# Stage order inside the software-pipelined loops of the attention and mLSTM mixers

A Trainium2 kernel in Tile, reviewed for correctness before it was run.

## The reference

~~~python
import math
import jax
import jax.numpy as jnp
from jax import lax
import numpy as np
D_MODEL = 1024
BATCH = 1
SEQ = 1024
DEPTH = 2
MIX_W = 256
N_BRANCH = 4
GM_CHUNK = 128
GM_GROUPS = 4
GM_GD = MIX_W // GM_GROUPS
ATT_HEADS = 4
ATT_HD = MIX_W // ATT_HEADS
DIL_PATTERNS = ((128, 1), (512, 4), (2048, 16))
ATT_BLOCK = 64
REL_BUCKETS = 32
REL_MAX_DIST = 1024
ML_HEADS = 4
ML_HD = MIX_W // ML_HEADS
ML_CHUNK = 64
ML_CONV = 3
POOL_WINDOWS = (2, 4, 8, 16)
POOL_GD = MIX_W // len(POOL_WINDOWS)
N_EXPERTS = 16
EXPERT_FF = 1024
EC_FACTOR = 2
DEEPNORM_ALPHA = (2 * DEPTH) ** 0.25
DEEPNORM_BETA = (8 * DEPTH) ** -0.25
LN_EPS = 1e-5
IN_SIZES = (MIX_W, MIX_W,
            3 * MIX_W,
            4 * MIX_W,
            2 * ML_HEADS, 2 * ML_HEADS,
            MIX_W,
            N_BRANCH * D_MODEL)
N_IN = 10 * MIX_W + 4 * ML_HEADS + N_BRANCH * D_MODEL
kernel_name = 'hybrid_gated_mixers_ec_moe_encoder'
def _standardize(x):
    xf = x.astype(jnp.float32)
    mu = jnp.mean(xf, axis=-1, keepdims=True)
    var = jnp.mean(jnp.square(xf - mu), axis=-1, keepdims=True)
    return (xf - mu) * lax.rsqrt(var + LN_EPS)
def layer_norm(x, g, b):
    return (_standardize(x) * g + b).astype(x.dtype)
def gmlp_spatial_gate(u, v, ln_g, ws, bs):
    B, S, _ = u.shape
    vn = (_standardize(v) * ln_g).astype(v.dtype)
    vc = vn.reshape(B, S // GM_CHUNK, GM_CHUNK, GM_GROUPS, GM_GD)
    mixed = jnp.einsum('gpq,bcqgd->bcpgd', ws, vc) + jnp.transpose(bs)[None, None, :, :, None]
    return u * mixed.reshape(B, S, MIX_W)
def t5_bucket(rel):
    half = REL_BUCKETS // 2
    max_exact = half // 2
    ret = jnp.where(rel > 0, half, 0)
    n = jnp.abs(rel)
    nf = jnp.maximum(n, 1).astype(jnp.float32)
    large = max_exact + (jnp.log(nf / max_exact) / math.log(REL_MAX_DIST / max_exact)
                         * (half - max_exact)).astype(jnp.int32)
    large = jnp.minimum(large, half - 1)
    return ret + jnp.where(n < max_exact, n, large)
def dilated_window_attention(q, k, v, rel_bias, window, dil):
    B, S, H, Dh = q.shape
    side = (window // 2) // dil
    L = S // dil
    nb = -(-L // ATT_BLOCK)
    Lp = nb * ATT_BLOCK
    def to_blocks(t):
        t = t.reshape(B, L, dil, H, Dh).transpose(0, 2, 3, 1, 4)
        t = jnp.pad(t, ((0, 0), (0, 0), (0, 0), (0, Lp - L), (0, 0)))
        return t.reshape(B, dil, H, nb, ATT_BLOCK, Dh)
    def band(t):
        tp = jnp.pad(t, ((0, 0), (0, 0), (0, 0), (1, 1), (0, 0), (0, 0)))
        return jnp.concatenate([tp[:, :, :, :-2], tp[:, :, :, 1:-1], tp[:, :, :, 2:]], axis=4)
    qb = to_blocks(q)
    kw = band(to_blocks(k))
    vw = band(to_blocks(v))
    rel_local = jnp.arange(3 * ATT_BLOCK)[None, :] - ATT_BLOCK - jnp.arange(ATT_BLOCK)[:, None]
    bias = jnp.transpose(rel_bias[t5_bucket(dil * rel_local)], (2, 0, 1))
    kpos = (jnp.arange(nb)[:, None] - 1) * ATT_BLOCK + jnp.arange(3 * ATT_BLOCK)[None, :]
    valid = (jnp.abs(rel_local) <= side)[None] & ((kpos >= 0) & (kpos < L))[:, None, :]
    logits = (jnp.einsum('brhnqd,brhnkd->brhnqk', qb, kw).astype(jnp.float32) * ATT_HD ** -0.5
              + bias[:, None].astype(jnp.float32))
    logits = jnp.where(valid, logits, -1e30)
    lse = jax.nn.logsumexp(logits, axis=-1)
    p = jnp.exp(logits - lse[..., None])
    o = jnp.einsum('brhnqk,brhnkd->brhnqd', p.astype(v.dtype), vw)
    o = o.reshape(B, dil, H, Lp, Dh)[:, :, :, :L].transpose(0, 3, 1, 2, 4).reshape(B, S, H, Dh)
    lse = lse.reshape(B, dil, H, Lp)[..., :L].transpose(0, 3, 1, 2).reshape(B, S, H)
    return o, lse
def dilated_mixture_attention(q, k, v, rel_bias):
    outs, lses = [], []
    for window, dil in DIL_PATTERNS:
        o, l = dilated_window_attention(q, k, v, rel_bias, window, dil)
        outs.append(o)
        lses.append(l)
    wts = jax.nn.softmax(jnp.stack(lses, axis=0), axis=0)
    return jnp.einsum('pbsh,pbshd->bshd', wts.astype(q.dtype), jnp.stack(outs, axis=0))
def depthwise_conv(x, w):
    K, C = w.shape
    pad = K // 2
    return lax.conv_general_dilated(x, w[:, None, :], window_strides=(1,),
                                    padding=[(pad, K - 1 - pad)],
                                    dimension_numbers=('NWC', 'WIO', 'NWC'),
                                    feature_group_count=C)
def mlstm_scan(q, k, v, li, lf):
    B, H, S, Dh = q.shape
    nc = S // ML_CHUNK
    def chunks(t):
        return jnp.moveaxis(t.reshape(B, H, nc, ML_CHUNK, *t.shape[3:]), 2, 0)
    tri = jnp.tril(jnp.ones((ML_CHUNK, ML_CHUNK), dtype=bool))
    def step(carry, inp):
        C, n, m = carry
        qc, kc, vc, lic, lfc = inp
        b = jnp.cumsum(lfc, axis=-1)
        D = jnp.where(tri, b[..., :, None] - b[..., None, :] + lic[..., None, :], -jnp.inf)
        m_inter = b + m[..., None]
        m_t = jnp.maximum(jnp.max(D, axis=-1), m_inter)
        inter_w = jnp.exp(m_inter - m_t)
        s = jnp.einsum('bhtd,bhsd->bhts', qc, kc) * jnp.exp(D - m_t[..., None])
        num = (jnp.einsum('bhts,bhsd->bhtd', s, vc)
               + inter_w[..., None] * jnp.einsum('bhvk,bhtk->bhtv', C, qc))
        den = jnp.sum(s, axis=-1) + inter_w * jnp.einsum('bhk,bhtk->bht', n, qc)
        h = num / jnp.maximum(jnp.abs(den), jnp.exp(-m_t))[..., None]
        g = b[..., -1]
        w_s = g[..., None] - b + lic
        m_new = jnp.maximum(g + m, jnp.max(w_s, axis=-1))
        decay = jnp.exp(g + m - m_new)
        ws = jnp.exp(w_s - m_new[..., None])
        C = decay[..., None, None] * C + jnp.einsum('bhs,bhsv,bhsk->bhvk', ws, vc, kc)
        n = decay[..., None] * n + jnp.einsum('bhs,bhsk->bhk', ws, kc)
        return (C, n, m_new), h
    init = (jnp.zeros((B, H, Dh, Dh), jnp.float32), jnp.zeros((B, H, Dh), jnp.float32),
            jnp.zeros((B, H), jnp.float32))
    _, hs = lax.scan(step, init, (chunks(q), chunks(k), chunks(v), chunks(li), chunks(lf)))
    return jnp.moveaxis(hs, 0, 2).reshape(B, H, S, Dh)
def bidirectional_mlstm(q, k, v, li, lf):
    flip = lambda t: jnp.flip(t, axis=2)
    fwd = mlstm_scan(q, k, v, li[0], lf[0])
    bwd = flip(mlstm_scan(flip(q), flip(k), flip(v), flip(li[1]), flip(lf[1])))
    return fwd + bwd
def head_norm(h, g):
    B, H, S, Dh = h.shape
    mu = jnp.mean(h, axis=-1, keepdims=True)
    var = jnp.mean(jnp.square(h - mu), axis=-1, keepdims=True)
    hn = (h - mu) * lax.rsqrt(var + LN_EPS)
    return hn.transpose(0, 2, 1, 3).reshape(B, S, H * Dh) * g
def pool_mixer(xd, pool_w, pool_scale):
    B, S, _ = xd.shape
    xg = xd.reshape(B, S, len(POOL_WINDOWS), POOL_GD).astype(jnp.float32)
    cs = jnp.pad(jnp.cumsum(xg, axis=1), ((0, 0), (1, 0), (0, 0), (0, 0)))
    pos = jnp.arange(S)
    outs = []
    for gi, win in enumerate(POOL_WINDOWS):
        lo = jnp.clip(pos - win // 2, 0, S)
        hi = jnp.clip(pos + win // 2, 0, S)
        cg = cs[:, :, gi]
        mean = (cg[:, hi] - cg[:, lo]) / (hi - lo).astype(jnp.float32)[None, :, None]
        outs.append(mean - xg[:, :, gi])
    pooled = jnp.stack(outs, axis=2).astype(xd.dtype)
    mixed = jnp.einsum('bsgi,gio->bsgo', pooled, pool_w)
    return mixed.reshape(B, S, MIX_W) * pool_scale
def mixer_sublayer(x, w_in, b_in, gm_ln_g, gm_ws, gm_bs, rel_bias, ml_conv, ml_fbias,
                   ml_norm_g, pool_w, pool_scale, w_branch, w_out):
    B, S, _ = x.shape
    h = jnp.einsum('bsd,dn->bsn', x, w_in) + b_in
    split_points = np.cumsum(IN_SIZES)[:-1].tolist()
    a_u, a_v, b_qkv, c_qkvo, c_ig, c_fg, d_x, gate_raw = jnp.split(h, split_points, axis=-1)
    y_a = gmlp_spatial_gate(jax.nn.gelu(a_u), jax.nn.gelu(a_v), gm_ln_g, gm_ws, gm_bs)
    qkv = b_qkv.reshape(B, S, 3, ATT_HEADS, ATT_HD)
    y_b = dilated_mixture_attention(qkv[:, :, 0], qkv[:, :, 1], qkv[:, :, 2], rel_bias)
    y_b = y_b.reshape(B, S, MIX_W)
    c_qk = jax.nn.silu(depthwise_conv(c_qkvo[..., :2 * MIX_W], ml_conv))
    heads = lambda t: t.reshape(B, S, ML_HEADS, ML_HD).transpose(0, 2, 1, 3).astype(jnp.float32)
    c_q = heads(c_qk[..., :MIX_W])
    c_k = heads(c_qk[..., MIX_W:]) * ML_HD ** -0.5
    c_v = heads(c_qkvo[..., 2 * MIX_W:3 * MIX_W])
    c_o = c_qkvo[..., 3 * MIX_W:]
    li = c_ig.reshape(B, S, 2, ML_HEADS).astype(jnp.float32).transpose(2, 0, 3, 1)
    lf = jax.nn.log_sigmoid(c_fg.reshape(B, S, 2, ML_HEADS).astype(jnp.float32)
                            + ml_fbias).transpose(2, 0, 3, 1)
    y_c = head_norm(bidirectional_mlstm(c_q, c_k, c_v, li, lf), ml_norm_g)
    y_c = (jax.nn.sigmoid(c_o.astype(jnp.float32)) * y_c).astype(x.dtype)
    y_d = pool_mixer(d_x, pool_w, pool_scale)
    ys = jnp.stack([y_a, y_b.astype(x.dtype), y_c, y_d.astype(x.dtype)], axis=2)
    proj = jnp.einsum('bsnc,ncd->bsnd', ys, w_branch)
    gates = jax.nn.sigmoid(gate_raw.reshape(B, S, N_BRANCH, D_MODEL))
    merged = jnp.einsum('bsnd,bsnd->bsd', gates, proj)
    return jnp.einsum('bsd,de->bse', merged, w_out)
def expert_choice_ffn(x, w_router, w1, w3, w2):
    B, T, D = x.shape
    cap = EC_FACTOR * T // N_EXPERTS
    aff = jax.nn.softmax(jnp.einsum('btd,de->bte', x, w_router).astype(jnp.float32), axis=-1)
    gate, idx = lax.top_k(jnp.swapaxes(aff, 1, 2), cap)
    xs = jax.vmap(lambda xb, ib: xb[ib])(x, idx)
    hid = jax.nn.silu(jnp.einsum('becd,edf->becf', xs, w1)) * jnp.einsum('becd,edf->becf', xs, w3)
    ye = jnp.einsum('becf,efd->becd', hid, w2) * gate[..., None].astype(x.dtype)
    scatter = lambda yb, ib: jnp.zeros((T, D), yb.dtype).at[ib.reshape(-1)].add(yb.reshape(-1, D))
    return jax.vmap(scatter)(ye, idx)
def setup_inputs(seed: int = 0) -> dict:
    key = jax.random.key(seed)
    ks = jax.random.split(key, 24)
    nrm = lambda k, shape, scale: jax.random.normal(k, shape, jnp.float32) * scale
    L = DEPTH
    return {
        'x': nrm(ks[0], (BATCH, SEQ, D_MODEL), 1.0),
        'w_in': nrm(ks[1], (L, D_MODEL, N_IN), D_MODEL ** -0.5),
        'b_in': nrm(ks[2], (L, N_IN), 0.02),
        'gm_ln_g': 1.0 + nrm(ks[3], (L, MIX_W), 0.02),
        'gm_ws': nrm(ks[4], (L, GM_GROUPS, GM_CHUNK, GM_CHUNK), GM_CHUNK ** -0.5),
        'gm_bs': 1.0 + nrm(ks[5], (L, GM_GROUPS, GM_CHUNK), 0.02),
        'rel_bias': nrm(ks[6], (REL_BUCKETS, ATT_HEADS), 0.3),
        'ml_conv': nrm(ks[7], (L, ML_CONV, 2 * MIX_W), ML_CONV ** -0.5),
        'ml_fbias': jnp.linspace(3.0, 6.0, ML_HEADS, dtype=jnp.float32) + nrm(ks[8], (L, 2, ML_HEADS), 0.1),
        'ml_norm_g': 1.0 + nrm(ks[9], (L, MIX_W), 0.02),
        'pool_w': nrm(ks[10], (L, len(POOL_WINDOWS), POOL_GD, POOL_GD), POOL_GD ** -0.5),
        'pool_scale': 1.0 + nrm(ks[11], (L, MIX_W), 0.02),
        'w_branch': nrm(ks[12], (L, N_BRANCH, MIX_W, D_MODEL), MIX_W ** -0.5),
        'w_out': nrm(ks[13], (L, D_MODEL, D_MODEL), D_MODEL ** -0.5 * DEEPNORM_BETA),
        'ln1_g': 1.0 + nrm(ks[14], (L, D_MODEL), 0.02),
        'ln1_b': nrm(ks[15], (L, D_MODEL), 0.02),
        'w_router': nrm(ks[16], (L, D_MODEL, N_EXPERTS), D_MODEL ** -0.5),
        'w_e1': nrm(ks[17], (L, N_EXPERTS, D_MODEL, EXPERT_FF), D_MODEL ** -0.5),
        'w_e3': nrm(ks[18], (L, N_EXPERTS, D_MODEL, EXPERT_FF), D_MODEL ** -0.5),
        'w_e2': nrm(ks[19], (L, N_EXPERTS, EXPERT_FF, D_MODEL), EXPERT_FF ** -0.5 * DEEPNORM_BETA),
        'ln2_g': 1.0 + nrm(ks[20], (L, D_MODEL), 0.02),
        'ln2_b': nrm(ks[21], (L, D_MODEL), 0.02),
    }
def reference(x, w_in, b_in, gm_ln_g, gm_ws, gm_bs, rel_bias, ml_conv, ml_fbias, ml_norm_g,
              pool_w, pool_scale, w_branch, w_out, ln1_g, ln1_b, w_router, w_e1, w_e3, w_e2,
              ln2_g, ln2_b):
    for l in range(DEPTH):
        mix = mixer_sublayer(x, w_in[l], b_in[l], gm_ln_g[l], gm_ws[l], gm_bs[l], rel_bias,
                             ml_conv[l], ml_fbias[l], ml_norm_g[l], pool_w[l], pool_scale[l],
                             w_branch[l], w_out[l])
        x = layer_norm(DEEPNORM_ALPHA * x + mix, ln1_g[l], ln1_b[l])
        ffn = expert_choice_ffn(x, w_router[l], w_e1[l], w_e3[l], w_e2[l])
        x = layer_norm(DEEPNORM_ALPHA * x + ffn, ln2_g[l], ln2_b[l])
    return x
_first_inputs = setup_inputs
def setup_inputs(seed=0):
    import zlib
    import numpy as np
    out = dict(_first_inputs(seed))
    spreads = {}
    factors = {'gm_ln_g': 8.0, 'gm_bs': 8.0, 'rel_bias': 6.208, 'ml_norm_g': 8.0, 'pool_scale': 8.0}
    for name, (base, spread) in spreads.items():
        noise = np.random.default_rng([zlib.crc32(name.encode()), seed]).standard_normal(out[name].shape)
        drawn = base * np.exp(spread * noise) if base else spread * noise
        out[name] = jnp.asarray(drawn.astype(out[name].dtype))
    for name, factor in factors.items():
        out[name] = (out[name] * factor).astype(out[name].dtype)
    return out
_narrow_inputs = setup_inputs
def setup_inputs(seed=0):
    out = dict(_narrow_inputs(seed))
    wider = {'gm_ln_g': 4.68, 'gm_bs': 4.07, 'ml_norm_g': 5.0, 'pool_scale': 3.13}
    for name, times in wider.items():
        mean = out[name].mean()
        out[name] = (mean + times * (out[name] - mean)).astype(out[name].dtype)
    return out
_drawn_inputs = setup_inputs
def setup_inputs(seed=0):
    import zlib
    import numpy as np
    out = dict(_drawn_inputs(seed))
    spreads = {}
    factors = {}
    for name, (base, spread) in spreads.items():
        noise = np.random.default_rng([zlib.crc32(name.encode()), seed]).standard_normal(out[name].shape)
        drawn = base * np.exp(spread * noise) if base else spread * noise
        out[name] = jnp.asarray(drawn.astype(out[name].dtype))
    for name, factor in factors.items():
        out[name] = (out[name] * factor).astype(out[name].dtype)
    return out
~~~

## The kernel before

This version passed the check below.

Parts that the change does not touch are left out, as marked.

~~~python
import math
from contextlib import ExitStack
import numpy as np
import concourse.bass as bass
import concourse.tile as tile
from concourse import mybir
from concourse._compat import with_exitstack
F32 = mybir.dt.float32
F32R = mybir.dt.float32r
BF = mybir.dt.bfloat16
I32 = mybir.dt.int32
AF = mybir.ActivationFunctionType
OP = mybir.AluOpType
AX = mybir.AxisListType
DEPTH = 2
S = 1024
D = 1024
MW = 256
NE = 16
CAP = 128
N_IN = 6672
ALPHA = float((2 * DEPTH) ** 0.25)
EPS = 1e-5
NEG = -1e30
RTW = 896
# ... lines 26 to 36 left out
C_ID, C_MF, C_MB, C_J, C_P, C_INV, C_EDGE = 0, 128, 256, 384, 392, 393, 395
NCONST = C_EDGE + 32
WHOLE_K = 3
# ... lines 40 to 126 left out
def tile_encoder_trunk(ctx: ExitStack, tc: tile.TileContext, I, out, dbg=None, depth=DEPTH):
    nc = tc.nc
    sp = ctx.enter_context(tc.tile_pool(name="slots", bufs=45))
    io = ctx.enter_context(tc.tile_pool(name="io", bufs=1))
    hp_ = ctx.enter_context(tc.tile_pool(name="half", bufs=3))
    cp = ctx.enter_context(tc.tile_pool(name="const", bufs=1))
    sm = ctx.enter_context(tc.tile_pool(name="small", bufs=2))
    ps = ctx.enter_context(tc.tile_pool(name="psum", bufs=8, space=bass.MemoryType.PSUM))
    dp = ctx.enter_context(tc.tile_pool(name="dram", bufs=1, space=bass.MemoryType.DRAM))
    ctx.enter_context(tc.manual_schedule())
    def slot(shape, dtype=F32, name="s"):
        return sp.tile(shape, dtype, tag="S", name=name)
    def half(shape, dtype=F32, name="h"):
        return hp_.tile(shape, dtype, tag="H", name=name)
    def bank(name="pt"):
        return ps.tile([128, 512], F32, tag="P", name=name)
    def dram(shape, name):
        return dp.tile(shape, F32, name=name)
    W = Weights(nc, slot)
    cst = cp.tile([128, NCONST], F32, name="cst")
# ... lines 147 to 149 left out
    ones = cp.tile([128, 128], F32, name="ones")
    nc.gpsimd.memset(ones, 1.0)
    mhalf = cp.tile([128, 32], F32, name="mhalf")
    nc.gpsimd.memset(mhalf, -0.5)
    tri_b = cp.tile([128, 128], BF, name="tri_b")
    iota_b = cp.tile([128, 128], BF, name="iota_b")
    ones_b = cp.tile([128, 128], BF, name="ones_b")
    nc.gpsimd.memset(ones_b, 1.0)
    aux = cp.tile([128, 8, NE, 5], BF, name="aux")
    pw_bd = cp.tile([128, 2, 128], F32, name="pw_bd")
# ... lines 160 to 167 left out
    def toeplitz():
        t5 = slot([33, RTW], F32, "t5")
        nc.gpsimd.dma_start(t5, I["t5"])
        rb = cp.tile([33, 4], F32, name="rb")
# ... lines 172 to 185 left out
    RT = dram([4, 128, RTW], "RT")
    GD = [dram([4, 8, 128, S], f"GD{l}") for l in range(depth)]
    YT = [[dram([2, 128, S], f"YT{l}_{n}") for n in range(4)] for l in range(depth)]
    VD = [dram([S, MW], f"VD{l}") for l in range(depth)]
    QK = [[dram([128, 2, S], f"QK{l}_{i}") for i in range(2)] for l in range(depth)]
    CO = [dram([128, 8, MW], f"CO{l}") for l in range(depth)]
    RD = [dram([16, 2, 2, 128], f"RD{l}") for l in range(depth)]
    AN = [dram([S, 8], f"AN{l}") for l in range(depth)]
    BN = [dram([S, 8], f"BN{l}") for l in range(depth)]
    X1 = [dram([S, D], f"X1{l}") for l in range(depth)]
    XA = [dram([S, D], f"XA{l}") for l in range(depth)]
    XN = [dram([S, D], f"XN{l}") for l in range(depth)]
# ... lines 198 to 201 left out
    P_ORDER = ["av", "au", "bv", "cv", "co", "cq", "ck", "dx", "bq", "bk"]
    FORM_B = {"cq", "ck", "dx", "bq", "bk"}
    BR = [0, 3, 2, 1]
# ... lines 205 to 277 left out
    def layer_vectors(l, BB=None, early=False):
        b = I["b_in"]
        if BB is None:
            BB = slot([128, 784], F32, "BB")
# ... lines 282 to 284 left out
        BC = slot([128, 512], F32, "BC")
        RV = slot([76, 128], F32, "RV")
# ... lines 287 to 302 left out
        GB = cp.tile([128, 520], F32, name="GB")
# ... lines 304 to 309 left out
        wr = cp.tile([128, 8, NE], F32, name="wr")
        nc.sync.dma_start(wr, I["w_router"][l].rearrange("(k p) e -> p k e", p=128))
        return dict(BB=BB, BC=BC, GB=GB, RV=RV, wsr=wsr, wr=wr)
    def late_vectors(L):
# ... lines 314 to 316 left out
        CV = cp.tile([128, 76], F32, name="CV")
        nc.vector.tensor_copy(CV, p[:, 0:76])
        CVh = cp.tile([128, 32], F32, name="CVh")
# ... lines 320 to 346 left out
    def ln_stats(z, eps):
        st = sm.tile([128, 2, 6], F32, name="st")
# ... lines 349 to 351 left out
    def ln_mv(st, eps):
        mv = sm.tile([128, 4], F32, name="mv", bufs=4)
# ... lines 354 to 384 left out
    def gmlp(l, L, T):
        u, v = T.pop("u"), T.pop("v")
        st = sm.tile([128, 8, 6], F32, name="gst", bufs=1)
        mv = sm.tile([128, 8, 2], F32, name="gmv", bufs=1)
# ... lines 389 to 393 left out
        ve = sm.tile([128, 8, 2], F32, name="gve", bufs=1)
# ... lines 395 to 420 left out
    def poolmix(l, L, T):
        X2 = T.pop("dx")
        CV = L["CV"]
        yt = pair([128, S], "yd")
        for ct in range(2):
            X = X2[ct]
            A, B = slot([128, 1040], F32, "pa"), slot([128, 1040], F32, "pb")
# ... lines 428 to 430 left out
            nc.vector.tensor_tensor(B[r0:, 2:1039], A[r0:, 1:1038], A[r0:, 3:1040], op=OP.add)
            yield
            if ct == 1:
                nc.vector.tensor_tensor(A[:, 4:1037], B[:, 2:1035], B[:, 6:1039], op=OP.add)
                yield
                nc.vector.tensor_tensor(B[64:, 8:1033], A[64:, 4:1029], A[64:, 12:1037], op=OP.add)
                yield
            C = slot([128, S], F32, "pc")
            for hh, src in ((0, A), (1, B)):
                r = slice(64 * hh, 64 * hh + 64)
                s = src[r, 8:1032]
                nc.vector.scalar_tensor_tensor(C[r], s, cst[r, C_INV + ct:C_INV + ct + 1], X[r, 8:1032],
                                               op0=OP.mult, op1=OP.subtract)
                for e0, t0 in ((0, 0), (8, S - 8)):
                    es = slice(C_EDGE + 16 * ct + e0, C_EDGE + 16 * ct + e0 + 8)
                    nc.vector.tensor_tensor(C[r, t0:t0 + 8], s[:, t0:t0 + 8], cst[r, es], op=OP.mult)
                    nc.vector.tensor_tensor(C[r, t0:t0 + 8], C[r, t0:t0 + 8], X[r, 8 + t0:16 + t0], op=OP.subtract)
                yield
            for hf in range(2):
                p = bank("pp")
                nc.tensor.matmul(p, pw_bd[:, ct, :], C[:, 512 * hf:512 * hf + 512], start=True, stop=True)
                nc.scalar.activation(yt[ct][:, 512 * hf:512 * hf + 512], p, AF.Copy, scale=CV[:, 42 + ct:43 + ct])
                yield
        store_y(l, 3, yt)
    def attention(l, L, T):
        qT, kT = T.pop("bq"), T.pop("bk")
        vd = VD[l]
        def rows(r0, ap):
            return bass.AP(tensor=vd.tensor, offset=vd.offset + r0 * MW, ap=ap)
        VA = pair([128, 4, MW], "VA")
        nc.gpsimd.dma_start(VA[0][:, 1:4, :], rows(64, [[MW, 128], [128 * MW, 3], [1, MW]]))
        nc.gpsimd.dma_start(VA[0][64:128, 0, :], rows(0, [[MW, 64], [1, MW]]))
        nc.gpsimd.dma_start(VA[0][0:64, 0, :], rows(960, [[MW, 64], [1, MW]]))
        nc.gpsimd.dma_start(VA[1], rows(448, [[MW, 128], [128 * MW, 4], [1, MW]]))
        biasA = slot([128, 4, 256], F32, "biasA")
        for h in range(4):
            toep(biasA[:, h, :], h, 0, 256)
        OT = [pair([128, S], f"OT{i}") for i in range(2)]
        MS = sm.tile([128, 16, 4, 2], F32, name="MS", tag="u1", bufs=1)
        VB, biasB = [], []
        yield
        st = {}
        def late():
            VB.extend(pair([128, 4, MW], "VB"))
            for kt in range(2):
                nc.gpsimd.dma_start(VB[kt], rows(512 * kt, [[4 * MW, 128], [1, 4 * MW]]))
            biasB.extend(pair([128, 2, 384], "biasB"))
            for h in range(4):
                toep(biasB[h // 2][:, h % 2, :], h, 384, 384)
        def qk(u):
            SL = slot([128, 4, 256], F32, "SL")
            pb = [bank("sq"), bank("sq")]
            k0, k1 = (64 if u == 0 else 0), (192 if u == 7 else 256)
            for h in range(4):
                pr, po = h // 2, 64 * (h % 2)
                if u < 8:
                    ql = qT[pr][po:po + 64, 128 * u:128 * u + 128]
                    kr = kT[pr][po:po + 64, 128 * u - 64 + k0:128 * u - 64 + k1]
                else:
                    hf, r = divmod(u - 8, 4)
                    ql = qT[pr][po:po + 64, 512 * hf + r:512 * hf + 512:4]
                    kr = kT[pr][po:po + 64, r:S:4]
                nc.tensor.matmul(pb[h % 2][:, 256 * pr + k0:256 * pr + k1], ql, kr,
                                 start=True, stop=True)
            for h in range(4):
                if u < 8:
                    bi = biasA[:, h, k0:k1]
                else:
                    hf = (u - 8) // 4
                    bi = biasB[h // 2][:, h % 2, 128 * (1 - hf):128 * (1 - hf) + 256]
                nc.vector.tensor_tensor_reduce(
                    out=SL[:, h, k0:k1], in0=pb[h % 2][:, 256 * (h // 2) + k0:256 * (h // 2) + k1], in1=bi,
                    scale=1.0, scalar=-3.0e38, op0=OP.add, op1=OP.max, accum_out=MS[:, u, h, 0:1])
            st[u] = (SL, k0, k1)
        def ex(u):
            SL, k0, k1 = st[u]
            NM = sm.tile([128, 4], F32, name="NM")
            nc.vector.tensor_scalar(NM, MS[:, u, :, 0], -1.0, None, op0=OP.mult)
            if k0 > 0:
                nc.gpsimd.memset(SL[:, :, 0:k0], 0.0)
            if k1 < 256:
                nc.gpsimd.memset(SL[:, :, k1:256], 0.0)
            for h in range(4):
                nc.scalar.activation(SL[:, h, k0:k1], SL[:, h, k0:k1], AF.Exp, bias=NM[:, h:h + 1],
                                     accum_out=MS[:, u, h, 1:2])
        def tr(u):
            SL, k0, k1 = st[u]
            PT = slot([128, 4, 2, 128], F32, "PT")
            for hp in range(2):
                p = bank("ptr")
                for a in range(2):
                    for kt in range(2):
                        nc.tensor.transpose(p[:, 256 * a + 128 * kt:256 * a + 128 * kt + 128],
                                            SL[:, 2 * hp + a, 128 * kt:128 * kt + 128], ident)
                pv = p.rearrange("p (a k q) -> p a k q", a=2, k=2)
                if hp == 0:
                    nc.scalar.copy(PT[:, 0:2], pv)
                else:
                    nc.vector.tensor_copy(PT[:, 2:4], pv)
            st[u] = PT
        def pvm(u):
            PT = st.pop(u)
            p = bank("pv")
            for h in range(4):
                pr, po = h // 2, 64 * (h % 2)
                for kt in range(2):
                    if u < 8:
                        j = (u + kt) % 8
                        vl = VA[j // 4][:, j % 4, 64 * h:64 * h + 64]
                    else:
                        vl = VB[kt][:, (u - 8) % 4, 64 * h:64 * h + 64]
                    nc.tensor.matmul(p[po:po + 64, 128 * pr:128 * pr + 128], vl, PT[:, h, kt, :],
                                     start=(kt == 0), stop=(kt == 1))
            uu = u % 8
            for pr in range(2):
                nc.scalar.copy(OT[u // 8][pr][:, 128 * uu:128 * uu + 128], p[:, 128 * pr:128 * pr + 128])
        for i in range(16 + 3):
            if i < 16:
                qk(i)
            if 0 <= i - 1 < 16:
                ex(i - 1)
            yield
            if 0 <= i - 2 < 16:
                tr(i - 2)
            yield
            if 0 <= i - 3 < 16:
                pvm(i - 3)
            if i == 5:
                late()
            yield
            if i == 10:
                nc.gpsimd.dma_start(AN[l].rearrange("(a q) e -> q a e", q=128),
                                    MS[:, 0:8].rearrange("p a h e -> p a (h e)"))
        del qT, kT, VA, VB, biasA, biasB
        nc.gpsimd.dma_start(BN[l].rearrange("(f i r) e -> i f (r e)", f=2, r=4),
                            MS[:, 8:16].rearrange("p (f r) h e -> p f (r h e)", f=2))
        OS = sm.tile([128, 16, 4, 2], F32, name="OS", tag="u2", bufs=1)
        nc.gpsimd.dma_start(OS[:, 0:8].rearrange("p a h e -> p a (h e)"),
                            BN[l].rearrange("(a q) e -> q a e", q=128))
        nc.gpsimd.dma_start(OS[:, 8:16].rearrange("p (f r) h e -> p f (r h e)", f=2),
                            AN[l].rearrange("(f i r) e -> i f (r e)", f=2, r=4))
        for _ in range(4):
            yield
        E = half([128, 4, 16, 4], F32, "attE")
        nc.vector.tensor_tensor(E[:, 0], MS[:, :, :, 0], OS[:, :, :, 0], op=OP.max)
        nc.vector.tensor_tensor(E[:, 1], MS[:, :, :, 0], E[:, 0], op=OP.subtract)
        nc.vector.tensor_tensor(E[:, 2], OS[:, :, :, 0], E[:, 0], op=OP.subtract)
        nc.scalar.activation(E[:, 1:3], E[:, 1:3], AF.Exp)
        yield
        nc.vector.tensor_tensor(E[:, 0], E[:, 1], MS[:, :, :, 1], op=OP.mult)
        nc.vector.tensor_tensor(E[:, 3], E[:, 2], OS[:, :, :, 1], op=OP.mult)
        nc.vector.tensor_tensor(E[:, 0], E[:, 0], E[:, 3], op=OP.add)
        nc.vector.reciprocal(E[:, 0], E[:, 0])
        nc.vector.tensor_tensor(E[:, 1], E[:, 1], E[:, 0], op=OP.mult)
        yield
        for i in range(2):
            for hf in range(2):
                EX = slot([128, 4, 4, 64], F32, "EX")
                u0 = 8 * i + 4 * hf
                nc.scalar.copy(EX, E[:, 1, u0:u0 + 4, :][:, :, :, None].to_broadcast([128, 4, 4, 64]))
                yield
                for pr in range(2):
                    p = bank("pw")
                    for j in range(4):
                        nc.tensor.transpose(p[:, 128 * j:128 * j + 128],
                                            EX[:, j, 2 * pr:2 * pr + 2, :].rearrange("p h e -> p (h e)"), ident)
                    o = OT[i][pr][:, 512 * hf:512 * hf + 512]
                    nc.vector.tensor_tensor(o, o, p, op=OP.mult)
                yield
        yt = pair([128, S], "yb")
        for pr in range(2):
            for hf in range(2):
                hs = slice(512 * hf, 512 * hf + 512)
                nc.vector.tensor_tensor(
                    yt[pr][:, hs].rearrange("p (i r) -> p i r", r=4),
                    OT[0][pr][:, hs].rearrange("p (i r) -> p i r", r=4),
                    OT[1][pr][:, hs].rearrange("p (r i) -> p i r", r=4), op=OP.add)
        store_y(l, 1, yt)
    def mlstm(l, L, T):
        CV, GB = L["CV"], L["GB"]
        IGF, VV = T.pop("igf"), T.pop("cv")
        pre = [T.pop("cq"), T.pop("ck")]
        nc.vector.tensor_tensor(IGF[:, 1], IGF[:, 1],
                                GB[:, 512:520].rearrange("p (d h) -> p d h", d=2)[:, :, None, :]
                                .to_broadcast([128, 2, 8, 4]), op=OP.add)
        p = bank("pr")
        for g in range(2):
            nc.tensor.transpose(p[:64, 128 * g:128 * g + 128], IGF[:, g].rearrange("p d c h -> p (d c h)"), ident)
        R2 = half([64, 2, 128], F32, "mrow2")
        R = slot([64, 8, 128], F32, "mrows")
        LI, Z = R2[:, 0, :], R2[:, 1, :]
        LF, Bc, ML, T0, T1, T2, T3, T4 = [R[:, i, :] for i in range(8)]
        nc.vector.tensor_copy(R2, p[:64, 0:256].rearrange("p (g s) -> p g s", g=2))
        yield
        nc.scalar.activation(T0, Z, AF.Abs)
        nc.scalar.activation(T0, T0, AF.Exp, scale=-1.0)
        nc.vector.tensor_scalar(T1, T0, 1.0, None, op0=OP.add)
        nc.scalar.activation(T2, T1, AF.Ln)
        nc.vector.scalar_tensor_tensor(T3, T1, 1.0, T0, op0=OP.subtract, op1=OP.subtract)
        nc.vector.reciprocal(T4, T1)
        nc.vector.tensor_tensor(T3, T3, T4, op=OP.mult)
        nc.vector.scalar_tensor_tensor(LF, Z, 0.0, T2, op0=OP.min, op1=OP.subtract)
        nc.vector.tensor_tensor(LF, LF, T3, op=OP.add)
        yield
        f, b = slice(0, 32), slice(32, 64)
        nc.vector.tensor_tensor_scan(Bc[f], ones[f], LF[f], 0.0, op0=OP.mult, op1=OP.add)
        nc.vector.tensor_tensor_scan(Bc[b][:, ::-1], ones[b], LF[b][:, ::-1], 0.0, op0=OP.mult, op1=OP.add)
        nc.vector.tensor_tensor_scan(ML[f], LF[f], LI[f], NEG, op0=OP.add, op1=OP.max)
        nc.vector.tensor_tensor_scan(ML[b][:, ::-1], LF[b][:, ::-1], LI[b][:, ::-1], NEG, op0=OP.add, op1=OP.max)
        gm = sm.tile([64, 2], F32, name="gm", bufs=1)
        for j, src in ((0, Bc), (1, ML)):
            nc.vector.tensor_copy(gm[f, j:j + 1], src[f, 127:128])
            nc.vector.tensor_copy(gm[b, j:j + 1], src[b, 0:1])
        yield
        p = bank("pr")
        for j in range(2):
            nc.tensor.transpose(p[0:1, 64 * j:64 * j + 64], gm[:, j:j + 1], ident[:64, :64])
        cr = sm.tile([1, 5, 64], F32, name="cr", tag="u0", bufs=1)
        def dch(ap, d):
            v = ap.rearrange("o (d c h) -> o d h c", d=2, c=8)[:, d]
            return v if d == 0 else v[:, :, ::-1]
        def dhc(ap, d):
            return ap.rearrange("o (d h c) -> o d h c", d=2, c=8)[:, d]
        for d in range(2):
            for j in range(2):
                nc.vector.tensor_copy(dhc(cr[:, j], d), dch(p[0:1, 64 * j:64 * j + 64], d))
        G0, ME, GZ, MN, MP = [cr[:, i] for i in range(5)]
        def first(ap):
            return ap.rearrange("o (r c) -> o r c", c=8)[:, :, 0]
        nc.vector.tensor_copy(GZ, G0)
        nc.vector.memset(first(GZ), NEG)
        nc.vector.tensor_tensor(first(ME), first(ME), first(G0), op=OP.max)
        nc.vector.tensor_tensor_scan(MN, GZ, ME, 0.0, op0=OP.add, op1=OP.max)
        nc.vector.memset(first(MP), 0.0)
        nc.vector.tensor_copy(MP.rearrange("o (r c) -> o r c", c=8)[:, :, 1:8],
                              MN.rearrange("o (r c) -> o r c", c=8)[:, :, 0:7])
        rr = sm.tile([1, 3, 64], F32, name="rr", bufs=1)
        nc.vector.tensor_tensor(GZ, G0, MN, op=OP.subtract)
        nc.vector.tensor_tensor(ME, GZ, MP, op=OP.add)
        for d in range(2):
            nc.vector.tensor_copy(dch(rr[:, 0], d), dhc(MP, d))
            nc.vector.tensor_copy(dch(rr[:, 1], d), dhc(GZ, d))
            nc.vector.tensor_copy(dch(rr[:, 2], d), dhc(ME, d))
        yield
# ... lines 675 to 678 left out
        mg = sm.tile([64, 2], F32, name="mg", bufs=1)
        nc.vector.tensor_copy(mg, p[:64, 0:2])
        decP = sm.tile([128, 2, 8, 2], F32, name="decP", bufs=1)
# ... lines 682 to 686 left out
        MT, RR, AA, IW, EM, WS = T0, T1, T2, T3, T4, Z
# ... lines 688 to 700 left out
        CL = sm.tile([128, 4, 2, 8, 4], F32, name="CL", bufs=1)
# ... lines 702 to 718 left out
                nc.vector.scalar_tensor_tensor(y, t, 1.0, y, op0=OP.add, op1=OP.mult)
                ys.append(y)
            qk.append(ys)
        del pre, x, t, ys, y
        qT, kT = qk
        yield
        kt = pair([128, 4, MW], "kt")
        for hf in range(2):
            for ct in range(2):
                p = bank("pk")
                for k in range(4):
                    c = 4 * hf + k
                    nc.tensor.transpose(p[:, 128 * k:128 * k + 128], kT[ct][:, 128 * c:128 * c + 128], ident)
                nc.scalar.copy(kt[hf][:, :, 128 * ct:128 * ct + 128], p.rearrange("p (k s) -> p k s", k=4))
            yield
        CS = pair([128, 8, 2, 65], "CS")
        for pr in range(2):
            nc.vector.memset(CS[pr][:, 0, 0], 0.0)
            nc.vector.memset(CS[pr][:, 7, 1], 0.0)
        wv = {}
        def mk_wv(i):
            w = half([128, 2, 4, 65], F32, "wv")
            for d in range(2):
                c = i if d == 0 else 7 - i
                nc.vector.tensor_tensor(w[:, d], VV[c // 4][:, c % 4],
                                        cWS[:, d, c, :][:, :, None].to_broadcast([128, 4, 65]), op=OP.mult)
            wv[i] = w
        mk_wv(0)
        yield
        for i in range(7):
            if i + 1 < 7:
                mk_wv(i + 1)
            w = wv.pop(i)
            for d in range(2):
                c, nx = (i, i + 1) if d == 0 else (7 - i, 6 - i)
                p = bank("pu")
                for pr in range(2):
                    nc.tensor.matmul(p[:, 130 * pr:130 * pr + 130], kt[c // 4][:, c % 4, 128 * pr:128 * pr + 128],
                                     w[:, d, 2 * pr:2 * pr + 2, :], start=True, stop=True)
                for pr in range(2):
                    for hh in range(2):
                        r = slice(64 * hh, 64 * hh + 64)
                        nc.vector.scalar_tensor_tensor(
                            CS[pr][r, nx, d, :], CS[pr][r, c, d, :], decP[r, d, c, pr:pr + 1],
                            p[r, 130 * pr + 65 * hh:130 * pr + 65 * hh + 65], op0=OP.mult, op1=OP.add)
            yield
        del w, kt
        HS = pair([128, 4, MW], "HS")
        st = {}
        def rload(c):
            Rb = slot([128, 2, 2, 2, 128], F32, "Rb")
            for d in range(2):
                nc.gpsimd.dma_start(Rb[:, d].rearrange("p e a s -> p (e a s)"),
                                    bass.AP(tensor=RD[l].tensor, offset=RD[l].offset + (d * 8 + c) * 512,
                                            ap=[[0, 128], [1, 512]]))
            st["r", c] = Rb
        def ea(c):
            Rb = st["r", c]
            for d in range(2):
                for h in range(4):
                    rv = Rb[:, d, h % 2, h // 2]
                    nc.vector.scalar_tensor_tensor(rv, rv, cA[:, d, c, h:h + 1], maskd[d], op0=OP.add, op1=OP.min)
            nc.scalar.activation(Rb, Rb, AF.Exp)
        def sc(c):
            p = [bank("ps"), bank("ps")]
            cs = slice(128 * c, 128 * c + 128)
            for h in range(4):
                pr, po = h // 2, 64 * (h % 2)
                nc.tensor.matmul(p[h % 2][:, 128 * pr:128 * pr + 128], kT[pr][po:po + 64, cs], qT[pr][po:po + 64, cs],
                                 start=True, stop=True)
            st["s", c] = p
        def wm(c):
            p, Rb = st.pop(("s", c)), st["r", c]
            for e in range(2):
                rv = Rb[:, :, e].rearrange("p d a s -> p d (a s)")
                nc.vector.scalar_tensor_tensor(rv, p[e][:, None, 0:256].to_broadcast([128, 2, 256]), 1.0 / 32, rv,
                                               op0=OP.mult, op1=OP.mult)
        def inter(c):
            pi = [bank("pi"), bank("pi")]
            for h in range(4):
                pr, po = h // 2, 64 * (h % 2)
                nc.tensor.matmul(pi[h % 2][:, 130 * pr:130 * pr + 130],
                                 qT[pr][po:po + 64, 128 * c:128 * c + 128],
                                 CS[pr][po:po + 64, c].rearrange("p d e -> p (d e)"), start=True, stop=True)
            N = half([128, 2, 4, 65], F32, "N")
            for e in range(2):
                nc.scalar.copy(N[:, :, e:4:2, :], pi[e][:, 0:260].rearrange("p (a d e) -> p d a e", a=2, d=2))
            nc.vector.tensor_tensor(N, N, cIW[:, :, c, :][:, :, :, None].to_broadcast([128, 2, 4, 65]), op=OP.mult)
            st["n", c] = N
        def pvm(c):
            Rb, N = st.pop(("r", c)), st["n", c]
            for d in range(2):
                p = bank("po")
                for h in range(4):
                    nc.tensor.matmul(p[:, 65 * h:65 * h + 65], Rb[:, d, h % 2, h // 2], VV[c // 4][:, c % 4, h, :],
                                     start=True, stop=True)
                nc.vector.tensor_tensor(N[:, d], N[:, d], p[:, 0:260].rearrange("p (h e) -> p h e", h=4), op=OP.add)
        def hn(c):
            N = st.pop(("n", c))
            dn = sm.tile([128, 2, 4], F32, name="dn")
            den = N[:, :, :, 64]
            nc.vector.scalar_tensor_tensor(dn, den, -1.0, den, op0=OP.mult, op1=OP.max)
            nc.vector.tensor_tensor(dn, dn, cEM[:, :, c, :], op=OP.max)
            nc.vector.reciprocal(dn, dn)
            nc.vector.tensor_tensor(N[:, :, :, 0:64], N[:, :, :, 0:64],
                                    dn[:, :, :, None].to_broadcast([128, 2, 4, 64]), op=OP.mult)
            nc.vector.tensor_tensor(HS[c // 4][:, c % 4].rearrange("p (h e) -> p h e", h=4), N[:, 0, :, 0:64],
                                    N[:, 1, :, 0:64], op=OP.add)
        rload(0)
        rload(1)
        yield
        for i in range(8 + 3):
            if i < 8:
                ea(i)
                sc(i)
                if i + 2 < 8:
                    rload(i + 2)
            yield
            if 0 <= i - 1 < 8:
                wm(i - 1)
                inter(i - 1)
            yield
            if 0 <= i - 2 < 8:
                pvm(i - 2)
            if 0 <= i - 3 < 8:
                hn(i - 3)
            yield
        del qT, kT, qk, CS, VV
        co = pair([128, 4, MW], "co")
        for hf in range(2):
            nc.gpsimd.dma_start(co[hf], CO[l][:, 4 * hf:4 * hf + 4, :])
        yield
        yt = pair([128, S], "yc")
        for hf in range(2):
            H = HS[hf]
            hs = H.rearrange("p c (h e) -> p (c h) e", e=64)
            mu = sm.tile([128, 16], F32, name="mu")
            va = sm.tile([128, 2, 16], F32, name="va")
            SQ = slot([128, 16, 64], F32, "SQ")
            nc.vector.tensor_reduce(mu, hs, axis=AX.X, op=OP.add)
            nc.vector.tensor_scalar(mu, mu, 1.0 / 64, None, op0=OP.mult)
            nc.vector.tensor_tensor(hs, hs, mu[:, :, None].to_broadcast([128, 16, 64]), op=OP.subtract)
            nc.scalar.activation(SQ, hs, AF.Square)
            yield
            nc.vector.tensor_reduce(va[:, 0], SQ, axis=AX.X, op=OP.add)
            nc.vector.tensor_scalar(va[:, 0], va[:, 0], 1.0 / 64, EPS, op0=OP.mult, op1=OP.add)
            nc.gpsimd.tensor_tensor(va[:, 1], va[:, 0], mhalf[:, 0:16], op=OP.pow)
            nc.vector.scalar_tensor_tensor(H, co[hf], 1.0, H, op0=OP.add, op1=OP.mult)
            yield
            nc.vector.tensor_tensor(hs, hs, va[:, 1][:, :, None].to_broadcast([128, 16, 64]), op=OP.mult)
            nc.vector.tensor_tensor(H, H, GB[:, None, 256:512].to_broadcast([128, 4, 256]), op=OP.mult)
            yield
            yield
            yield from transposes_to(yt, H, hf)
        store_y(l, 2, yt)
    def mixers_main(l, L, T, XT, rows):
        BB, BC = L.pop("BB"), L.pop("BC")
        def tile_a(t, nm, ncol, wk, evac):
            p = bank("pa")
            for k in range(8):
                if t == 0:
                    for k0, k1, i in names[l, nm]:
                        if k == k0:
                            wh, wl = W.get(i)
                            for kk in range(k0, k1):
                                wk[kk] = (wh[:, kk - k0], wl[:, kk - k0])
                mm3(p[:, :ncol], xt_cols(XT[0], k, 128 * t, 128), xt_cols(XT[1], k, 128 * t, 128), wk[k][0], wk[k][1], k == 0, k == 7)
            evac(t, p)
            if t == 7:
                for _, _, i in names[l, nm]:
                    W.done(i)
        def form_a(nm, ncol, evac):
            wk = {}
            for t in range(8):
                tile_a(t, nm, ncol, wk, evac)
                yield
        def form_b(i, evac):
            wh, wl = W.get(i)
            for hf in range(2):
                p = bank("pb")
                for k in range(8):
                    mm3(p, wh[:, k], wl[:, k], xt_cols(XT[0], k, 512 * hf, 512), xt_cols(XT[1], k, 512 * hf, 512),
                        k == 0, k == 7)
                    if k == 3:
                        yield
                evac(hf, p)
                if hf == 1:
                    W.done(i)
                yield
        def ev_gelu(dst, b0):
            def f(t, p):
                o = dst[t // 4][:, t % 4, :]
                nc.vector.tensor_tensor(o, p[:, 0:256], BB[:, b0:b0 + 256], op=OP.add)
                nc.scalar.activation(o, o, AF.Gelu_apprx_tanh)
            return f
        T["v"] = pair([128, 4, MW], "gv")
        T["u"] = pair([128, 4, MW], "gu")
        ev_v, ev_u = ev_gelu(T["v"], 256), ev_gelu(T["u"], 0)
        wv, wu = {}, {}
        apply, stats = rows
        stats(0)
        xr = {0: apply(0)}
        stats(1)
        if l:
            W.step()
            W.step()
        to_xt(xr.pop(0), 0, XT)
        xr[1] = apply(1)
        stats(2)
        for t in range(8):
            if t + 2 < 8 and t:
                xr[t + 2] = apply(t + 2)
            if 0 < t < 7:
                to_xt(xr.pop(t + 1), t + 1, XT)
            if t == 0:
                xr[t + 2] = apply(t + 2)
            tile_a(t, "av", 256, wv, ev_v)
            if t + 3 < 8:
                stats(t + 3)
            tile_a(t, "au", 256, wu, ev_u)
            if t == 0:
                to_xt(xr.pop(1), 1, XT)
            yield
        del xr, wv, wu, apply, stats, rows
        late_vectors(L)
        CV, CVh = L["CV"], L["CVh"]
        T["ready_a"] = True
        if l == 0:
            consts_late()
            toeplitz()
        bvt = {}
        IGF = sm.tile([128, 2, 2, 8, 4], F32, name="IGF", bufs=1)
        def ev_bv(t, p):
            q = t // 4
            if t % 4 == 0:
                bvt[0] = slot([128, 4, MW], F32, "bvt")
            nc.vector.tensor_tensor(bvt[0][:, t % 4, :], p[:, 0:256], BB[:, 512:768], op=OP.add)
            nc.vector.tensor_tensor(IGF[:, :, :, t, :], p[:, 256:272].rearrange("p (g d h) -> p g d h", g=2, d=2),
# ... lines 957 to 961 left out
        VV = pair([128, 4, 4, 65], "VV")
# ... lines 963 to 1063 left out
    def out_main(l, L, MG, xsrc, R, nxt):
        CV, gw = L["CV"], L.pop("wr")
        bw = half([128, 8, NE], F32, name="bw")
        gs = sm.tile([128, 2, NE], F32, name="gs", bufs=1)
        gc = sm.tile([128, 2, NE], F32, name="gc", bufs=1)
# ... lines 1069 to 1074 left out
        LG = pair([128, D], "lg")
# ... lines 1076 to 1115 left out
        BUDGET = {2: 26, 3: 28, 5: 31, 6: 35}
        for t in range(8):
# ... lines 1118 to 1122 left out
            st = sm.tile([128, 2, 6], F32, name="st")
# ... lines 1124 to 1155 left out
    def affinities(L, t, p, mv, R):
        AF_, gc = R[0], L["gc"]
        rs = sm.tile([128, 4 + NE], F32, name="rs")
# ... lines 1159 to 1167 left out
    def topk_stage(R, t0, t):
# ... lines 1169 to 1195 left out
        TB = [tb[:, i, :] for i in range(8)]
# ... lines 1197 to 1249 left out
    def topk(l, R):
# ... lines 1251 to 1253 left out
        th = sm.tile([128, NE], F32, name="th", bufs=1)
        GE = sm.tile([128, 2, 8, NE], BF, name="GE", tag="u2", bufs=1)
        Q = half([128, 4, 8, NE], F32, "Q")
# ... lines 1257 to 1273 left out
        need = sm.tile([128, NE], F32, name="need", bufs=1)
# ... lines 1275 to 1277 left out
        pos = sm.tile([128, 8, NE], F32, name="pos", tag="u1", bufs=1)
# ... lines 1279 to 1285 left out
    def moe(l, pos, tail):
        st = {}
        def pick(e):
# ... lines 1289 to 1298 left out
            ax = sm.tile([128, 8], F32, name="ax", bufs=4)
            idx = sm.tile([128, 1], I32, name="idx", bufs=4)
# ... lines 1301 to 1312 left out
            xw = sm.tile([128, 128], F32, name="xw", tag="u2", bufs=1)
# ... lines 1314 to 1381 left out
        def y(e):
# ... lines 1383 to 1385 left out
            ye = io.tile([128, D], F32, name="ye")
# ... lines 1387 to 1419 left out
        for t in range(8):
# ... lines 1421 to 1425 left out
            if t == 0:
                LG = pair([128, D], "lg2")
# ... lines 1428 to 1438 left out
        for k, _ in enumerate(prod("w2", NE - 1, hT, py)):
# ... lines 1440 to 1443 left out
            if k == 2:
                nc.vector.tensor_scalar(ax[:, 5:6], ax[:, 0:1], 128.0, ax[:, 1:2], op0=OP.mult, op1=OP.add)
                nc.vector.tensor_scalar(ax[:, 5:6], ax[:, 5:6], 1.0, None, op0=OP.add)
                d8 = sm.tile([128, 8], F32, name="d8")
# ... lines 1448 to 1473 left out
    def finish(l, tail):
        zs, LG = tail[0], tail[4]
        mvs, ps_ = {}, tail[5]
        def stats(t):
            z = zs[t]
            st = sm.tile([128, 2, 6], F32, name="st")
# ... lines 1480 to 1496 left out
    def finish_last(l, tail):
        zs, yeh, yel, ohT, LG, pf = tail
        pend = {}
        for t in range(8 + 1):
            if t < 8:
# ... lines 1502 to 1504 left out
                st = sm.tile([128, 2, 6], F32, name="st")
# ... lines 1506 to 1528 left out
    LV = {}
    for l in range(depth):
        T = {}
# ... lines 1532 to 1534 left out
        L = LV.pop(l)
# ... lines 1536 to 1540 left out
        XT = alloc_xt()
# ... lines 1542 to 1544 left out
        MG = [[slot([128, 2, 512], F32, f"mg{i}{hf}") for hf in range(2)] for i in range(4)]
# ... lines 1546 to 1548 left out
        AF_ = sm.tile([128, 8, NE], F32, name="aff", tag="u0", bufs=1)
        R = (AF_, half([NE, 128], F32, "TK"), [0])
# ... lines 1551 to 1570 left out
_INS = ['x', 'w_in', 'b_in', 'gm_ln_g', 'gm_ws', 'gm_bs', 'rel_bias', 'ml_conv', 'ml_fbias', 'ml_norm_g',
        'pool_w', 'pool_scale', 'w_branch', 'w_out', 'ln1_g', 'ln1_b', 'w_router', 'w_e1', 'w_e3', 'w_e2',
        'ln2_g', 'ln2_b']
def kernel(**inputs):
# ... lines 1575 to 1583 left out
    for name, a in src.items():
        arrays[f"in_{name}_dram"] = a
        args[name] = nc.dram_tensor(f"in_{name}_dram", a.shape, mybir.dt.from_np(a.dtype), kind="ExternalInput").ap()
    out = nc.dram_tensor("out_0_dram", (S, D), F32, kind="ExternalOutput").ap()
# ... lines 1588 to 1592 left out
~~~

## The change

The change re-times stages of two hand-pipelined loops. In attention, the probability-times-value stage of unit `i - 3` is issued at the start of a trip, so TensorE has ready work ahead of the new score matmuls. In the mLSTM, the inter-chunk matmul for chunk `i` is issued together with the score matmul of the same chunk instead of one trip later. The arithmetic of every stage is unchanged.

~~~diff
--- before.py
+++ after.py
@@ -544,18 +544,18 @@
             uu = u % 8
             for pr in range(2):
                 nc.scalar.copy(OT[u // 8][pr][:, 128 * uu:128 * uu + 128], p[:, 128 * pr:128 * pr + 128])
         for i in range(16 + 3):
+            if 0 <= i - 3 < 16:
+                pvm(i - 3)
             if i < 16:
                 qk(i)
             if 0 <= i - 1 < 16:
                 ex(i - 1)
             yield
             if 0 <= i - 2 < 16:
                 tr(i - 2)
             yield
-            if 0 <= i - 3 < 16:
-                pvm(i - 3)
             if i == 5:
                 late()
             yield
             if i == 10:
@@ -832,12 +832,12 @@
                 ea(i)
                 sc(i)
                 if i + 2 < 8:
                     rload(i + 2)
+                inter(i)
             yield
             if 0 <= i - 1 < 8:
                 wm(i - 1)
-                inter(i - 1)
             yield
             if 0 <= i - 2 < 8:
                 pvm(i - 2)
             if 0 <= i - 3 < 8:
~~~

## The check

The check is the build for the chip, then a run in the instruction-level simulator with its race detector on. The run must end, and the outputs must be finite and agree with the reference within bounds. The ways it can end:

A. it passes
B. a data race: two accesses to the same memory (SBUF, PSUM or DRAM) that nothing orders, a PSUM bank conflict among them
C. a semaphore race: a wait that different increments can meet, or an increment or clear that is not ordered with a wait and can change what the wait sees
D. deadlock or hang: instructions wait on each other for ever, whether the build finds the cycle, the simulator stops, or the run times out
E. NaN or inf turns up in an output or on the way
F. wrong values: finite, but they differ from the reference by more than the check allows
G. a read of memory that was never written or still holds another tile's data, or an access out of bounds
H. the build refuses the kernel: no space, an operand or instruction that the hardware rules do not allow, or a check of the builder such as low-precision accumulation
I. the chip stops the program with an error

## The review, before the run

**Attention, order of stages.** `tr(u)` runs in trip u+2 and stores `st[u] = PT`. `pvm(u)` now runs first in trip u+3, so its `st.pop(u)` still finds `PT`. The loop has 19 trips, so `pvm(15)` runs in trip 18. `VB` and `biasB` are filled by `late()` in trip 5. They are first used by `qk(8)` in trip 8 and `pvm(8)` in trip 11. Safe.

**Attention, space.** `pvm(i-3)` now comes before `qk(i)` and `tr(i-2)` in the same trip. A `PT` is therefore returned earlier and pressure on tag "S" falls. `pv` takes one bank and is drained by the two `nc.scalar.copy` calls in the same section. The two `sq` banks are drained by the reductions of `qk`. Safe.

**mLSTM, data.** `inter(c)` reads `qT`, `CS` and `cIW`, all complete before the loop. `inter(i)` sits under `if i < 8`, so it runs eight times. `pvm(c)` in trip c+2 and `hn(c)` in trip c+3 still follow it. Values and indices do not change, and no read precedes its write.

**mLSTM, PSUM.** `sc(i)` holds two banks until `wm(i)` in the next trip. When `inter(i)` is issued, `ps(i-1)` and `ps(i)` hold four banks and `pi` takes two more. That makes six of eight, where the earlier peak was four. `form_b` can keep one bank across a yield, giving seven. This fits among the visible holders, with less margin.

**mLSTM, the `N` buffers.** `N = half([128, 2, 4, 65], F32, "N")` uses tag "H" of the pool opened with `bufs=3`. `N(c)` is first written by `nc.scalar.copy(N[:, :, e:4:2, :], ...)` in `inter(c)`. It is last read in `hn(c)`, in the third section of trip c+3.

- Before: `inter(i-1)` ran in the second section of trip i. Live at that point were `N(i-1)`, `N(i-2)` and `N(i-3)`. `hn(i-4)` had finished in the previous trip, so exactly three were live in three slots.
- After: `inter(i)` runs in the first section of trip i. Live are `N(i)`, `N(i-1)`, `N(i-2)` and `N(i-3)`, since `hn(i-3)` comes two yields later in the same trip. That is four live in three slots.

The first instance is trip 3. `N(0)`, `N(1)` and `N(2)` fill tag "H". The ScalarE copy into `N(3)` needs a slot, and the earliest one returned is `N(0)`, after the VectorE instructions of `hn(0)`.

VectorE already has `nc.vector.tensor_tensor(N, N, cIW...)` for `N(3)` ahead of `hn(0)` in program order. That multiply waits for the ScalarE copy, the copy waits for the slot, and the slot waits for `hn(0)`, which stands behind the multiply. This is a cycle.

**Could reordering break the cycle?** `hn(0)` depends only on `pvm(0)` from trip 2, so a scheduler free to hoist it would escape. The body, however, runs under `ctx.enter_context(tc.manual_schedule())`, and the yields hand-place every stage, which points to program order being kept. No line raises `bufs=3` or moves `hn` earlier. Other "H" users (among them `mrow2`, `wv`, `attE`) can only reduce the room.

**Races and semaphores.** All synchronisation is generated from tile accesses. The moved calls use the same tiles and add no hand-written semaphore or untracked address. No numerical change is made.

The place that deserves the least trust is `inter(i)` against the three "H" slots at trip 3. The failure expected is a slot deadlock reported when the kernel is built.

Chances: A 13%, B 1%, C 1%, D 79%, E 0%, F 1%, G 1%, H 4%, I 0%.

Forecast: D.

## The result

The version deadlocked.

~~~text
DeadlockException: Deadlock detected!
Tile N_3101 (needed by I-3102, InstTensorCopy from kernel.py::805) is waiting for a slot of tag 'H' of pool 'half' (bufs=3); all of that tag's slots are held by N_2862, N_2937, N_3014.
Tile po_3141 (needed by I-3142, InstMatmult from kernel.py::813) is waiting for a slot of tag 'P' of pool 'psum' (bufs=8); all of that tag's slots are held by pb_3107, pi_3095, pi_3096, po_3135, ps_2999, ps_3000, ps_3086, ps_3087.
If the tiles on a line above must be live at the same time, raise bufs= for their tag or give some of them another tag.
  line 1588, in kernel: with _tile.TileContext(nc) as tc:
~~~

## The repair

A later version passed the same check. Against the failing version:

~~~diff
--- before.py
+++ after.py
@@ -822,24 +822,25 @@
             nc.vector.reciprocal(dn, dn)
             nc.vector.tensor_tensor(N[:, :, :, 0:64], N[:, :, :, 0:64],
                                     dn[:, :, :, None].to_broadcast([128, 2, 4, 64]), op=OP.mult)
             nc.vector.tensor_tensor(HS[c // 4][:, c % 4].rearrange("p (h e) -> p h e", h=4), N[:, 0, :, 0:64],
                                     N[:, 1, :, 0:64], op=OP.add)
         rload(0)
         rload(1)
         yield
         for i in range(8 + 3):
+            if 0 <= i - 1 < 8:
+                inter(i - 1)
             if i < 8:
                 ea(i)
                 sc(i)
                 if i + 2 < 8:
                     rload(i + 2)
-                inter(i)
             yield
             if 0 <= i - 1 < 8:
                 wm(i - 1)
             yield
             if 0 <= i - 2 < 8:
                 pvm(i - 2)
             if 0 <= i - 3 < 8:
                 hn(i - 3)
             yield
~~~

## Which parts matter

Each of these was run through the same check:

- only the part of the repair at lines 831 to 831 (from `if i < 8:`) of the failing version: deadlocked, as before

## Why

The fault is the new place of `inter(i)`, under `if i < 8:` in the first section of each mLSTM trip. The tile it creates, `N = half([128, 2, 4, 65], F32, "N")`, takes a slot of tag "H", and the pool has `bufs=3`. `N(c)` is first written by `nc.scalar.copy(N[:, :, e:4:2, :], ...)` in `inter(c)`. It is last read in `hn(c)`, in the third section of trip c+3.

Code order around the stop:
- Trips 0, 1 and 2 write `N(0)`, `N(1)` and `N(2)`. These are the holders, and all three slots are taken.
- Trip 3, first section: `inter(3)` issues the ScalarE copy into `N(3)`, the waiter, and then the VectorE multiply by `cIW`, which needs that copy.
- Trip 3, second section: `wm(2)`. Third section: `pvm(1)`, then `hn(0)`, the last reader of `N(0)`.

The copy waits for a slot, and the slot waits for `hn(0)` on VectorE. `hn(0)` stands behind the multiply in VectorE's order, and the multiply waits for the copy. That closes the cycle.

The message's `N_3101`, with three holders all named N, is therefore `N(3)`. Before trip 3 fewer than three older N tiles exist, and trip 3 cannot be passed. The layer is not named in the message.

The second line of the message follows from the first. `ps_2999` and `ps_3000` lie between `N_2937` and `N_3014`, so they come from `sc(2)`. `ps_3086` and `ps_3087` come from `sc(3)`, and `pi_3095` and `pi_3096` from `inter(3)`. `po_3135` and `po_3141` are the two banks of `pvm(1)`.

The `sc(2)` banks would be freed by `wm(2)`, which comes before `pvm(1)` in code. They are still held, so VectorE stopped at or before `wm(2)`, as the cycle predicts. The `pi` banks wait for the stalled ScalarE copies. `po_3135` waits for a VectorE add further back. With one `pb` bank that makes eight, and TensorE stops at line 813.

The repair has two parts. Deleting `inter(i)` removes the cause. Inserting `inter(i - 1)` at the head of the trip puts the work back. When it runs in trip i, `hn(i-4)` has already been issued at the end of trip i-1. Only `N(i-1)`, `N(i-2)` and `N(i-3)` are live, three in three slots. This is a cure: the lifetime again fits the pool, and no check is loosened.

The run with only the inserted lines still deadlocked. `inter(i)` remained in it, so the fourth live tile remained too. The deletion alone was not run. By the code it would leave `st["n", c]` missing when `pvm` reads it.

The other half of the change, `pvm(i - 3)` moved to the head of the attention trip, is untouched by the repair. It stands in the version that passed, so by itself it does not bring the deadlock about.

The evidence does not settle whether, with a fourth "H" slot, eight PSUM banks would have sufficed (not run). The multiply is not named by the tool. Its part is read from the code.

## On a chip

The build stopped, so no program exists to run on a chip. If this order were emitted with the same waits, ScalarE and VectorE would wait on each other for ever and the run would hang: the Trainium skill's page "Debugging Trainium Hangs" lists an unsatisfiable set of dependencies or semaphore waits as a cause of kernel hangs. That such a program would hang is an inference from this page and the code (not run).

## The review in hindsight

The review was right in letter, cause and trip. The deciding step was to count live `N` tiles at their first write against `bufs=3`, before and after: "That is four live in three slots." It then showed that the only release, `hn(0)`, stands behind the multiply of `N(3)` on VectorE, which turns a mere wait into a cycle.

Its PSUM count was narrower than it sounds. "That makes six of eight" was taken at the moment `inter(i)` is issued and did not follow TensorE on into `pvm`, which takes `po` banks while the `ps` and `pi` banks are still stuck. The tool's second line shows all eight banks held. The figure "the earlier peak was four" also takes for granted that `wm(i-1)` has finished before `inter(i-1)` takes its banks, which the code does not force. Neither point affects the forecast, since the bank line follows from the slot line.

That program order is kept under `manual_schedule()` was inferred from its name and the placed yields. The result agrees with it.

## What to carry to other kernels

When a stage of a software-pipelined loop moves to an earlier section, recount the live copies of every tile it first writes, from first write to last read in sections and not only in trips, and compare with `bufs`. If the count exceeds the slots, look for the releasing instruction: when program order is kept and it stands in code behind one that needs the new tile on the same engine, the build deadlocks. In a message with several lines, look for the line that closes a cycle without the others, and repair that cause first.
